# Transformer layer with forgetting attention, RMS norms and gated feed-forward

A Trainium2 kernel in raw Bass, and a series of changes to it. Each change is traced through the code, then its result is given.

The kernel runs one queue per engine and orders the engines with explicit semaphores. SP loads weights in units, two buffers deep; ACT and the vector engine split each unit into a high and a low part (`w_hi`, `w_lo`), and PE forms each weight and attention product from three matmuls. While PE projects head `h`, the attention of head `h - 1` is interleaved into the sixteen slots of that chunk, with Pool supplying normalisation factors and the forget bias. Finished heads but the last are collected in `rows_flat` and copied into `act_hi`, the last goes there straight from `X[0]`, then the output projection, a gated feed-forward loop over `NP` column parts and the residual sums follow. The `G` and `X` banks in PSUM are handed over by counts such as `slot_done`, `bank_free`, `tr_lo` and `o_read`.

## The inputs

The reference program's inputs, by name, type and shape:

~~~text
x: float32 [1, 512, 2048]
mix_norm_g: float32 [1, 2048]
ffn_norm_g: float32 [1, 2048]
fox_w_in: float32 [1, 2048, 6160]
fox_b_f: float32 [1, 16]
fox_q_norm_g: float32 [1, 128]
fox_k_norm_g: float32 [1, 128]
fox_w_out: float32 [1, 2048, 2048]
pool_w: float32 [0, 4, 512, 512]
pool_b: float32 [0, 2048]
pool_scale: float32 [0, 2048]
ffn_w_gate_up: float32 [1, 2048, 11264]
ffn_w_down: float32 [1, 5632, 2048]
~~~

## The kernel

This version passes the check below. Parts that the changes do not touch are left out, as marked.

~~~python
from contextlib import ExitStack
import numpy as np
import concourse.bass as bass
from concourse import mybir
P = 128
F32 = mybir.dt.float32
F32R = mybir.dt.float32r
ALU = mybir.AluOpType
ACT = mybir.ActivationFunctionType
AX = mybir.AxisListType
EPS = 1e-6
NEG_INF = -1e30
BIG = 3.0e38
def encoder_layer(nc, x, mix_g, ffn_g, w_in, b_f, g_q, g_k, w_out, w_gu, w_down, y):
    S, D = x.shape
    NH = b_f.shape[1]
    HD = g_q.shape[1]
    FF = w_down.shape[0]
    NT = S // P
    KU = 4
    KG = D // (KU * P)
    NK = D // P
    CW = 512
    ND = D // CW
    NP = FF // CW
    QKV = 3 * HD
    assert NT == 4 and KG == 4 and ND == 4 and HD == P and S == CW and NH == 16 and FF % CW == 0
    U_OUT = KG * NH
    U_FFN = U_OUT + KG * ND
    U_LOOP = U_FFN + 8
    U_END = U_LOOP + 12 * (NP - 1)
    B_OUT, B_FFN = 4 * NH, 4 * NH + 4 * ND
    B_LOOP = B_FFN + 8
    B_END = B_LOOP + 24 * (NP - 1)
    OFF = [0, 128, 384, 768]
    SW = 1280
    dram_c = nc.dram_tensor("c_scratch", (NH, S), F32, kind="Internal").ap()
    ctx = ExitStack()
    with ctx:
        def sb(name, shape, dt=F32):
            return ctx.enter_context(nc.sbuf_tensor(name, shape, dt))
        def sem(name):
            return ctx.enter_context(nc.semaphore(name))
# ... lines 44 to 98 left out
        G = [ctx.enter_context(nc.psum_tensor(f"gemm{i}", [P, CW], F32)) for i in range(4)]
        X = [ctx.enter_context(nc.psum_tensor(f"aux{i}", [P, CW], F32)) for i in range(4)]
# ... lines 101 to 138 left out
        def landed(pair, j, in_proj):
            n = pair + j // 2 + 1
            return 48 * n if in_proj else 16 * n + 32 * (U_OUT // 2)
        def fixed(n):
            return isinstance(n, int)
        block = ctx.enter_context(nc.Block())
        @block.sync
        def _(sp):
            def load(pair, j, dst, src):
                if not (fixed(pair) and 2 * pair + j < 2):
                    sp.wait_ge(w_lo_done, 2 * (2 * pair + j - 1))
                sp.dma_start(dst, src).then_inc(w_ld[j % 2], 16)
# ... lines 151 to 154 left out
            def load_in(h, kg):
                for s in range(3):
                    load(2 * h, kg, w_raw[:, kg % 2, :, s * HD:(s + 1) * HD],
                         w_in_v[kg, :, :, s, bass.ts(h, HD)])
            def load_c(h):
                if not (fixed(h) and h == 0):
                    sp.wait_ge(bias_done, h)
                sp.dma_start(c_key[:], dram_c[bass.ds(h, 1), :].broadcast_to((P, S)))\
                    .then_inc(ckey_ld, 16)
# ... lines 164 to 189 left out
            def load_gate_up(pair, j0, p, first_col):
                for kg in range(KG):
                    load(pair, j0 + kg, w_raw[:, kg % 2], w_gu_v[kg][:, :, bass.ds(p * CW + first_col, CW)])
# ... lines 193 to 209 left out
            sp.wait_ge(y_stored, 16 * (ND - 1 + NT))
        def on_its_own(engine):
            engine.wait_ge(consts, 2)
        @block.gpsimd
        def _(pool):
            g = nc.gpsimd
            g.memset(ident[:], 0.0).then_inc(consts_step, 1)
            g.memset(causal[:], 1.0).then_inc(consts_step, 1)
            g.memset(neg_half[:], -0.5)
            pool.wait_ge(consts_step, 2)
            g.affine_select(out=ident[:], in_=ident[:], compare_op=ALU.not_equal, fill=1.0, base=0,
                            pattern=[[-1, P]], channel_multiplier=1).then_inc(consts, 1)
            g.affine_select(out=causal[:], in_=causal[:], compare_op=ALU.is_ge, fill=0.0, base=0,
                            pattern=[[1, S]], channel_multiplier=-1).then_inc(consts, 1)
            def inv_rms(n, in_sum, out):
                pool.wait_ge(sum_done, n + 1)
                g.tensor_scalar(mean_t[:], in_sum, 1.0 / D, EPS, ALU.mult, ALU.add).then_inc(rms_step, 1)
                pool.wait_ge(rms_step, 2 * n + 1)
                g.tensor_tensor(out, mean_t[:], neg_half[:], ALU.pow).then_inc(rms_step, 1)
                pool.wait_ge(rms_step, 2 * n + 2)
            def factors(h, t):
                n = NT * h + t
                on_its_own(pool)
                pool.wait_ge(ssqk_done, n + 1)
                g.tensor_scalar(mean_qk[:, t], ss_qk[:, t], rms_sq[:, t:t + 1], EPS,
                                ALU.mult, ALU.add).then_inc(fac_step, 1)
                on_its_own(pool)
                pool.wait_ge(fac_step, 2 * n + 1)
                g.tensor_tensor(inv_qk[:, t], mean_qk[:, t], neg_half[:, 0:2], ALU.pow)\
                    .then_inc(fac_step, 1)
                on_its_own(pool)
                pool.wait_ge(fac_step, 2 * n + 2)
                g.tensor_scalar(fac_qk[:, t], inv_qk[:, t], rms_x[:, t:t + 1], None, ALU.mult)\
                    .then_inc(fac_done, 1)
            def bias(h):
                on_its_own(pool)
                if not (fixed(h) and h == 0):
                    pool.wait_ge(max_done, NT * h)
                pool.wait_ge(ckey_ld, 16 * (h + 1))
                g.tensor_copy(c_query[:], c_cols[:, :, bass.ds(h, 1)].rearrange("p t o -> p (t o)"))\
                    .then_inc(bias_step, 1)
                on_its_own(pool)
                pool.wait_ge(bias_step, 2 * h + 1)
                for i in range(NT):
                    last = g.tensor_scalar(bias_t[:, OFF[i]:OFF[i] + P * (i + 1)],
                                           c_key[:, 0:P * (i + 1)], -1.0, c_query[:, i:i + 1],
                                           ALU.mult, ALU.add)
                last.then_inc(bias_step, 1)
                on_its_own(pool)
                pool.wait_ge(bias_step, 2 * h + 2)
                for i in range(NT):
                    dg = bias_t[:, OFF[i] + P * i:OFF[i] + P * (i + 1)]
                    last = g.affine_select(out=dg, in_=dg, compare_op=ALU.is_ge, fill=NEG_INF, base=0,
                                           pattern=[[-1, P]], channel_multiplier=1)
                last.then_inc(bias_done, 1)
            inv_rms(0, ss_sum[:], rms_x[:])
            g.tensor_tensor(mean_t[:], rms_x[:], rms_x[:], ALU.mult).then_inc(rms_step, 1)
            pool.wait_ge(rms_step, 3)
            g.tensor_scalar(rms_sq[:], mean_t[:], 1.0 / HD, None, ALU.mult).then_inc(rms_done, 1)
            pool.wait_ge(rms_done, 1)
            for t in range(3):
                factors(0, t)
            factors(0, 3)
            pool.wait_ge(ccol_read, 1)
            bias(0)
            bias(1)
            for t in range(3):
                factors(1, t)
            with pool.Fori(2, NH) as h:
                factors(h - 1, 3)
                bias(h)
                for t in range(3):
                    factors(h, t)
            factors(NH - 1, 3)
            pool.wait_ge(sum_done, 2)
            g.tensor_scalar(mean_t[:], ss_sum[:], 1.0 / D, EPS, ALU.mult, ALU.add).then_inc(rms_step, 1)
            pool.wait_ge(rms_step, 4)
            g.tensor_tensor(rms_x[:], mean_t[:], neg_half[:], ALU.pow).then_inc(rms_done, 1)
            pool.wait_ge(rms2_done, 1)
            def scale_silu(p, j):
                pool.wait_ge(silu_done, 4 * p + j + 1)
                g.tensor_tensor(silu_t[:, j], silu_t[:, j], rms2_b[:], ALU.mult).then_inc(silu_scaled, 1)
            with pool.Fori(0, NP) as p:
                for j in range(4):
                    scale_silu(p, j)
        @block.tensor
        def _(pe):
            mm = nc.tensor.matmul
            def three(out, a_hi, a_lo, b_hi, b_lo, first, last):
                mm(out, a_hi, b_hi, start=first, stop=False)
                mm(out, a_hi, b_lo, start=False, stop=False)
                return mm(out, a_lo, b_hi, start=False, stop=last)
            def wait_unit(pair, j):
                pe.wait_ge(w_lo_done, 2 * (2 * pair + j) + 2)
            def rows_slot(bank, j, k0, t, first, last, width=CW, src_hi=act_hi, src_lo=act_lo):
                for k in range(KU):
                    i = three(bank[:, 0:width],
                              src_hi[:, k0 + k, bass.ts(t, P)], src_lo[:, k0 + k, bass.ts(t, P)],
                              w_hi[:, j % 2, k, 0:width], w_lo[:, j % 2, k, 0:width],
                              first and k == 0, last and k == KU - 1)
                i.then_inc(slot_done, 1)
            def cols_slot(bank, j, k0, f, first, last):
                for k in range(KU):
                    i = three(bank[:, :],
                              w_hi[:, j % 2, k, bass.ts(f, P)], w_lo[:, j % 2, k, bass.ts(f, P)],
                              act_hi[:, k0 + k, :], act_lo[:, k0 + k, :],
                              first and k == 0, last and k == KU - 1)
                i.then_inc(slot_done, 1)
            def transpose_rows(n0, kg):
                for i in range(KU):
                    if n0 + KU * kg + i >= KU:
                        pe.wait_ge(tr_lo, n0 + KU * kg + i - KU + 1)
                    for t in range(NT):
                        last = nc.tensor.transpose(X[i][:, bass.ts(t, P)], rows[:, kg, t, bass.ts(i, P)],
                                                   ident[:])
                    last.then_inc(tr_done, 1)
            def qk_transpose(h, t):
                if t == 0 and not (fixed(h) and h == 0):
                    pe.wait_ge(o_read, h)
                pe.wait_ge(qk_norm, NT * h + t + 1)
                nc.tensor.transpose(X[0][:, bass.ts(t, P)], qk_raw[:, t, 0:HD], ident[:])
                i = nc.tensor.transpose(X[1][:, bass.ts(t, P)], qk_raw[:, t, HD:2 * HD], ident[:])
                if t == NT - 1:
                    i.then_inc(qk_tr, 1)
            def scores(h):
                pe.wait_ge(qk_lo, 2 * h + 2)
                dst = [X[2][:, 0:128], X[2][:, 128:384], X[3][:, 0:384], X[0][:, 0:512]]
                for i in range(NT):
                    n = P * (i + 1)
                    last = three(dst[i], qT_hi[:, bass.ts(i, P)], qT_lo[:, bass.ts(i, P)],
                                 kT_hi[:, 0:n], kT_lo[:, 0:n], True, True)
                    if i > 0:
                        last.then_inc(score_done, 1)
            def prob_transpose(h):
                pe.wait_ge(prob_done, h + 1)
                for j, dst in enumerate((X[1][:, 0:512], X[2][:, 0:384], X[3][:, 0:256], X[3][:, 256:384])):
                    for i in range(j, NT):
                        last = nc.tensor.transpose(dst[:, bass.ts(i - j, P)],
                                                   prob[:, OFF[i] + P * j:OFF[i] + P * (j + 1)], ident[:])
                    if j != 2:
                        last.then_inc(pT_done, 1)
            def weighted_v(h):
                pe.wait_ge(pT_lo_done, 3 * h + 3)
                off = [0, 512, 896, 1152]
                for j in range(NT):
                    n = S - P * j
                    i = three(X[0][:, P * j:S], v_hi[:, j], v_lo[:, j],
                              pT_hi[:, off[j]:off[j] + n], pT_lo[:, off[j]:off[j] + n],
                              j == 0, j == NT - 1)
                i.then_inc(o_done, 1)
            ATTN = {0: [("qk", 0), ("qk", 1)], 1: [("qk", 2)], 2: [("qk", 3)], 4: [("scores",)],
                    9: [("prob",)], 11: [("v",)]}
            ATTN_LAST = {0: [("qk", 0), ("qk", 1)], 1: [("qk", 2)], 2: [("qk", 3)], 3: [("scores",)],
                         7: [("prob",)], 8: [("v",)]}
            def attention(plan, s, h):
                for piece in plan.get(s, ()):
                    if piece[0] == "qk":
                        qk_transpose(h, piece[1])
                    elif piece[0] == "scores":
                        scores(h)
                    elif piece[0] == "prob":
                        prob_transpose(h)
                    else:
                        weighted_v(h)
            def forget_sums():
# ... lines 375 to 388 left out
                i.then_inc(c_done, 1)
            def in_chunk(h, first=False, second=False):
                width = QKV + NH if first else QKV
                for kg in range(KG):
                    wait_unit(2 * h, kg)
                    for t in range(NT):
                        s = KG * kg + t
                        if kg == 0 and not first:
                            pe.wait_ge(bank_free, NT * (h - 1) + t + 1)
                        if first and t == 0:
                            pe.wait_ge(tr_lo, KU * kg + KU)
                        rows_slot(G[t], kg, KU * kg, t, kg == 0, kg == KG - 1, width)
                        if first and t == 1 and kg < KG - 1:
                            pe.wait_ge(x_ld[kg + 1], 16)
                            transpose_rows(0, kg + 1)
                        if second and s == 2:
                            forget_sums()
                        if second and s == 4:
                            pe.wait_ge(crow_read, 1)
                            pe.wait_ge(ccol_read, 1)
                        if not first:
                            attention(ATTN, s, h - 1)
# ... lines 411 to 435 left out
            def ffn_start(s):
# ... lines 437 to 439 left out
                if s == 6:
# ... lines 441 to 444 left out
                    mm(X[0][:], causal_r[:, P:2 * P], diag_lo.rearrange("p t c -> p (t c)"),
                       start=False, stop=True).then_inc(rms2_mm, 1)
                if s in (3, 7, 11):
                    pe.wait_ge(tr_lo, NK + KU * (s // 4 + 1) + KU)
            def ffn_chunk(banks, pair, j0, free=None, between=None):
                for kg in range(KG):
                    wait_unit(pair, j0 + kg)
                    for f in range(4):
                        if kg == 0 and free is not None:
                            pe.wait_ge(bank_free, free + f + 1)
                        cols_slot(banks[f], kg, KU * kg, f, kg == 0, kg == KG - 1)
                        if between:
                            between(KG * kg + f)
            def down_chunk(pair, j0, part, free):
                pe.wait_ge(hid_lo_done, 4 * part + 4)
                for d in range(ND):
                    wait_unit(pair, j0 + d)
                    for t in range(NT):
                        pe.wait_ge(bank_free, free + 4 * (d - 1) + t + 1)
                        rows_slot(X[t], d, 0, t, True, True, src_hi=hid_hi, src_lo=hid_lo)
            pe.wait_ge(tr_lo, NK + KU)
            ffn_chunk(G, U_FFN // 2, 0, B_FFN - 4, ffn_start)
# ... lines 467 to 476 left out
        def _(act):
            a = nc.scalar
            def split_hi(pair, j, half, in_proj=False, first=False):
                width = QKV if in_proj else CW
                if half == 0:
                    act.wait_ge(w_ld[j % 2], landed(pair, j, in_proj))
                    if not (fixed(pair) and 2 * pair + j < 2):
                        act.wait_ge(slot_done, 4 * (2 * pair + j - 1))
                k = slice(2 * half, 2 * half + 2)
                if first:
                    a.activation(w_hi[:, j % 2, k, QKV:QKV + NH],
                                 wf_raw[:, KU * j + 2 * half:KU * j + 2 * half + 2, :], ACT.Copy)
                a.activation(w_hi[:, j % 2, k, 0:width], w_raw[:, j % 2, k, 0:width], ACT.Copy)\
                    .then_inc(w_hi_done, 1)
            def load_small(dst, src):
                act.dma_start(dst, src).then_inc(small_ld, 16)
            load_small(gain_rows[0:NK, :], mix_g.rearrange("o (k p) -> (o k) p", p=P))
            load_small(gain_rows[NK:2 * NK, :], ffn_g.rearrange("o (k p) -> (o k) p", p=P))
            load_small(gain_rows[2 * NK:2 * NK + 1, :], g_q)
            load_small(gain_rows[2 * NK + 1:2 * NK + 2, :], g_k)
            load_small(b_f_all[:], b_f.broadcast_to((P, NH)))
            act.dma_start(wf_raw[:], w_in[:, 3 * D:3 * D + NH].rearrange("(k p) c -> p k c", p=P))\
                .then_inc(wf_ld, 16)
            def transposed_hi(n, kg, i):
                act.wait_ge(tr_done, n + KU * kg + i + 1)
                a.activation(act_hi[:, KU * kg + i, :], X[i][:], ACT.Copy,
                             scale=gain[:, n + KU * kg + i:n + KU * kg + i + 1]).then_inc(tr_hi, 1)
            def x_squares(d, t):
                if t == 0:
                    act.wait_ge(x_ld[d], 16)
                squares(NT * d + t, d, t)
            def x1_squares(d, t):
                act.wait_ge(bank_free, B_OUT + NT * d + t + 1)
                squares(NT * ND + NT * d + t, d, t)
            def squares(n, d, t):
                if n >= 2:
                    act.wait_ge(ssx_done, n - 1)
                a.activation(junk_act[:, n % 2], rows[:, d, t, :], ACT.Square, accum_out=ss_x[:, t, d:d + 1])\
                    .then_inc(ssx_done, 1)
            def evac(h, t):
                act.wait_ge(slot_done, 4 * (KG * h + KG - 1) + t + 1)
                a.activation(v_hi[:, t], G[t][:, 2 * HD:QKV], ACT.Copy, scale=rms_x[:, t:t + 1])
                a.activation(qk_raw[:, t, :], G[t][:, 0:2 * HD], ACT.Copy).then_inc(evac_act, 1)
            def qk_split(h):
                act.wait_ge(qk_tr, h + 1)
                a.activation(qT_hi, X[0][:], ACT.Copy, scale=gain_q[:]).then_inc(qk_hi, 1)
                a.activation(kT_hi, X[1][:], ACT.Copy, scale=gain[:, 2 * NK + 1:2 * NK + 2])\
                    .then_inc(qk_hi, 1)
            def exps(h):
                for i in range(NT):
                    act.wait_ge(max_done, NT * h + i + 1)
                    pr = prob[:, OFF[i]:OFF[i] + P * (i + 1)]
                    a.activation(pr, pr, ACT.Exp, bias=neg_max[:, i:i + 1], scale=-1.0,
                                 accum_out=p_sum[:, i:i + 1]).then_inc(exp_done, 1)
            def prob_split(h):
                for n, (bank, o, w) in enumerate(((X[1], 0, 512), (X[2], 512, 384), (X[3], 896, 384))):
                    act.wait_ge(pT_done, 3 * h + n + 1)
                    a.activation(pT_hi[:, o:o + w], bank[:, 0:w], ACT.Copy).then_inc(pT_hi_done, 1)
            def out_read(h):
                act.wait_ge(o_done, h + 1)
                a.activation(rows_flat[:, bass.ts(h, S)], X[0][:], ACT.Copy).then_inc(o_read, 1)
            def heads_hi(h0, n, u):
                act.wait_ge(slot_done, 4 * (u + 1))
                act.wait_ge(o_read, h0 + n)
                a.activation(act_hi[:, h0:h0 + n, :].rearrange("p h c -> p (h c)"),
                             rows_flat[:, h0 * S:(h0 + n) * S], ACT.Copy).then_inc(oT_hi_done, 1)
            def in_chunk(h, second=False, last=False):
                for s in range(16):
                    kg = s // 4
                    if s == 0:
                        evac(h - 1, 3)
                        if second:
                            act.wait_ge(zabs_done, 1)
                            a.activation(z_log[:], z_abs[:], ACT.Exp, scale=-1.0).then_inc(zexp_done, 1)
                            act.wait_ge(zexp_done, 1)
                            a.activation(z_abs[:], z_log[:], ACT.Ln, bias=1.0).then_inc(zlog_done, 1)
                    if s % 2 == 0:
                        split_hi(2 * h, kg + 1, s % 4 // 2, in_proj=not (last and kg == 3))
                    if s == 3:
                        if second:
                            act.wait_ge(c_done, 1)
                            a.activation(c_rows[:], X[2][0:NH, :], ACT.Copy).then_inc(crow_read, 1)
                        qk_split(h - 1)
                    if s == 6:
                        exps(h - 1)
                    if s == 10:
                        prob_split(h - 1)
                    if s == 12:
                        out_read(h - 1)
                    if last and s in (6, 9, 13):
                        g = {6: 0, 9: 1, 13: 2}[s]
                        heads_hi(4 * g, 2, KG * h + g)
                        heads_hi(4 * g + 2, 2, KG * h + g)
                    if s >= 13:
                        evac(h, s - 13)
            act.wait_ge(gain_T, 1)
            a.activation(gain[:], G[0][:, 0:2 * NK + 2], ACT.Copy).then_inc(gain_done, 1)
            act.wait_ge(gain_done, 1)
            a.activation(gain_q[:], gain[:, 2 * NK:2 * NK + 1], ACT.Copy, scale=float(HD) ** -0.5)
            act.wait_ge(wf_ld, 16)
            split_hi(0, 0, 0, in_proj=True, first=True)
            for i in range(KU):
                transposed_hi(0, 0, i)
            split_hi(0, 0, 1, in_proj=True, first=True)
            for kg in range(KG):
                if kg < KG - 1:
                    for i in range(KU):
                        transposed_hi(0, kg + 1, i)
                for half in range(2):
                    split_hi(0, kg + 1, half, in_proj=True, first=kg < KG - 1)
                for t in range(NT):
                    x_squares(kg, t)
            act.wait_ge(rms_done, 1)
            for t in range(3):
                evac(0, t)
            in_chunk(1, second=True)
            with act.Fori(2, NH - 1) as h:
                in_chunk(h)
            in_chunk(NH - 1, last=True)
            for d in range(ND):
                for s in range(16):
                    if s == 0 and d == 0:
                        evac(NH - 1, 3)
                    if s == 0 and d > 0:
                        x1_squares(d - 1, 3)
                    if s % 2 == 0:
                        split_hi(U_OUT // 2, KG * d + s // 4 + 1, s % 4 // 2)
                    if d == 0:
# ... lines 605 to 613 left out
                        if s == 10:
                            act.wait_ge(o_done, NH)
                            a.activation(act_hi[:, NH - 1, :], X[0][:], ACT.Copy).then_inc(oT_hi_done, 1)
                    if d == ND - 1 and s in (6, 10, 14):
                        for i in range(KU):
                            transposed_hi(NK, s // 4 - 1, i)
                    if s >= 13:
                        x1_squares(d, s - 13)
            def silu(p, j, free):
                act.wait_ge(bank_free, free + j + 1)
                a.activation(silu_t[:, j], silu_t[:, j], ACT.Silu).then_inc(silu_done, 1)
            def hidden_hi(j, free):
                act.wait_ge(bank_free, free + j + 1)
                a.activation(hid_hi[:, j], hid_raw[:, j % 2], ACT.Copy).then_inc(hid_hi_done, 1)
            def gate0(s):
                if s == 0:
                    x1_squares(ND - 1, 3)
                if s == 2:
                    for i in range(KU):
                        transposed_hi(NK, 3, i)
                if s == 7:
                    act.wait_ge(rms2_mm, 1)
                    a.activation(rms2_b[:], X[0][:], ACT.Copy).then_inc(rms2_done, 1)
                if s >= 13:
                    silu(0, s - 13, B_FFN)
            def chunk(pair, j0, before):
                for s in range(16):
                    before(s)
                    if s % 2 == 0:
                        split_hi(pair, j0 + s // 4 + 1, s % 4 // 2)
            def up0(s):
                if s == 0:
                    silu(0, 3, B_FFN)
                if s >= 13:
                    hidden_hi(s - 13, B_LOOP - 4)
            chunk(U_FFN // 2, 0, gate0)
            chunk(U_FFN // 2, 4, up0)
            with act.Fori(1, NP) as p:
                pair = 6 * (p - 1) + U_LOOP // 2
                b0 = 24 * (p - 1) + B_LOOP
                def gate(s):
                    if s == 0:
                        hidden_hi(3, b0 - 4)
                    if s >= 13:
                        silu(p, s - 13, b0)
                def down(s):
                    if s == 0:
                        silu(p, 3, b0)
                def up(s):
                    if s >= 13:
                        hidden_hi(s - 13, b0 + 20)
# ... lines 665 to 668 left out
            for j in range(1, ND):
                for half in range(2):
                    split_hi(U_END // 2, j, half)
        @block.vector
        def _(dve):
            v = nc.vector
            def split_lo(pair, j, half, width=CW, first=False):
                dve.wait_ge(w_hi_done, 2 * (2 * pair + j) + half + 1)
                k = slice(2 * half, 2 * half + 2)
                if first:
                    cols = slice(QKV, QKV + NH)
                    v.tensor_tensor(w_lo[:, j % 2, k, cols],
                                    wf_raw[:, KU * j + 2 * half:KU * j + 2 * half + 2, :],
                                    f32(w_hi[:, j % 2, k, cols]), ALU.subtract)
                v.tensor_tensor(w_lo[:, j % 2, k, 0:width], w_raw[:, j % 2, k, 0:width],
                                f32(w_hi[:, j % 2, k, 0:width]), ALU.subtract).then_inc(w_lo_done, 1)
            def scaled_lo(out, src, scale, hi):
                return v.scalar_tensor_tensor(out, src, scale, f32(hi), ALU.mult, ALU.subtract)
            def transposed_lo(n, kg, i):
                k = KU * kg + i
                dve.wait_ge(tr_hi, n + k + 1)
                scaled_lo(act_lo[:, k, :], X[i][:], gain[:, n + k:n + k + 1], act_hi[:, k, :])\
                    .then_inc(tr_lo, 1)
            def row_sums(n):
                dve.wait_ge(ssx_done, NT * ND * (n + 1))
                v.tensor_reduce(ss_sum[:], ss_x[:], AX.X, ALU.add).then_inc(sum_done, 1)
            def evac(h, t, first=False):
                dve.wait_ge(evac_act, NT * h + t + 1)
                if first:
                    v.scalar_tensor_tensor(z[:, t], G[t][:, QKV:QKV + NH], rms_x[:, t:t + 1], b_f_all[:],
                                           ALU.mult, ALU.add).then_inc(z_done, 1)
                scaled_lo(v_lo[:, t], G[t][:, 2 * HD:QKV], rms_x[:, t:t + 1], v_hi[:, t])\
                    .then_inc(bank_free, 1)
                if not (fixed(h) and NT * h + t == 0):
                    dve.wait_ge(ssqk_done, NT * h + t)
                for s in range(2):
                    qk = qk_raw[:, t, s * HD:(s + 1) * HD]
                    last = v.tensor_tensor_reduce(out=junk_dve[:, s], in0=qk, in1=qk, scale=1.0, scalar=0.0,
                                                  op0=ALU.mult, op1=ALU.add, accum_out=ss_qk[:, t, s:s + 1])
                last.then_inc(ssqk_done, 1)
            def normalise_qk(h, t):
                dve.wait_ge(fac_done, NT * h + t + 1)
                for s in range(2):
                    qk = qk_raw[:, t, s * HD:(s + 1) * HD]
                    last = v.tensor_scalar(qk, qk, fac_qk[:, t, s:s + 1], None, ALU.mult)
                last.then_inc(qk_norm, 1)
            def qk_split(h):
                dve.wait_ge(qk_hi, 2 * h + 1)
                scaled_lo(qT_lo, X[0][:], gain_q[:], qT_hi).then_inc(qk_lo, 1)
                dve.wait_ge(qk_hi, 2 * h + 2)
                scaled_lo(kT_lo, X[1][:], gain[:, 2 * NK + 1:2 * NK + 2], kT_hi).then_inc(qk_lo, 1)
            def biased_scores(h):
                on_its_own(dve)
                dve.wait_ge(bias_done, h + 1)
                src = [X[2][:, 0:128], X[2][:, 128:384], X[3][:, 0:384], X[0][:, 0:512]]
                for i in range(NT):
                    if i != 1:
                        on_its_own(dve)
                        dve.wait_ge(score_done, 3 * h + max(i, 1))
                    c = slice(OFF[i], OFF[i] + P * (i + 1))
                    v.tensor_tensor_reduce(out=prob[:, c], in0=src[i], in1=bias_t[:, c], scale=-1.0,
                                           scalar=BIG, op0=ALU.add, op1=ALU.min,
                                           accum_out=neg_max[:, i:i + 1]).then_inc(max_done, 1)
            def normalise_prob(h):
                dve.wait_ge(exp_done, NT * h + NT)
                v.reciprocal(p_inv[:], p_sum[:]).then_inc(inv_done, 1)
                dve.wait_ge(inv_done, h + 1)
                for i in range(NT):
                    pr = prob[:, OFF[i]:OFF[i] + P * (i + 1)]
                    last = v.tensor_scalar(pr, pr, p_inv[:, i:i + 1], None, ALU.mult)
                last.then_inc(prob_done, 1)
            def prob_split(h):
                for n, (bank, o, w) in enumerate(((X[1], 0, 512), (X[2], 512, 384), (X[3], 896, 384))):
                    dve.wait_ge(pT_hi_done, 3 * h + n + 1)
                    v.tensor_tensor(pT_lo[:, o:o + w], bank[:, 0:w], f32(pT_hi[:, o:o + w]), ALU.subtract)\
                        .then_inc(pT_lo_done, 1)
            heads_split = [0]
            def heads_lo(h0, n):
                heads_split[0] += 1
                dve.wait_ge(oT_hi_done, heads_split[0])
                v.tensor_tensor(act_lo[:, h0:h0 + n, :].rearrange("p h c -> p (h c)"),
                                rows_flat[:, h0 * S:(h0 + n) * S],
                                f32(act_hi[:, h0:h0 + n, :]).rearrange("p h c -> p (h c)"),
                                ALU.subtract).then_inc(oT_lo_done, 1)
            def log_forget():
                dve.wait_ge(z_done, NT)
                v.scalar_tensor_tensor(z_abs[:], z[:], -1.0, z[:], ALU.mult, ALU.max).then_inc(zabs_done, 1)
                dve.wait_ge(zlog_done, 1)
                v.scalar_tensor_tensor(logf[:], z[:], 0.0, z_abs[:], ALU.min, ALU.subtract)\
                    .then_inc(logf_done, 1)
                dve.wait_ge(logf_done, 1)
                v.tensor_copy(logf_hi[:], logf[:]).then_inc(logf_hi_done, 1)
                dve.wait_ge(logf_hi_done, 1)
                v.tensor_tensor(logf_lo[:], logf[:], f32(logf_hi[:]), ALU.subtract).then_inc(logf_split, 1)
            def in_chunk(h, second=False, last=False):
                for s in range(16):
                    kg = s // 4
                    if s == 0:
                        normalise_qk(h - 1, 2)
                        evac(h - 1, 3, first=second)
                        if second:
                            log_forget()
                    if s % 2 == 0:
                        split_lo(2 * h, kg + 1, s % 4 // 2, CW if last and kg == 3 else QKV)
                    if s == 0:
                        normalise_qk(h - 1, 3)
                    if s == 3:
                        if second:
                            dve.wait_ge(c_done, 2)
                            v.tensor_copy(c_cols[:].rearrange("p t h -> p (t h)"), X[3][:, 0:NT * NH])\
                                .then_inc(ccol_read, 1)
                        qk_split(h - 1)
                    if s == 5:
                        biased_scores(h - 1)
                    if s == 8:
                        normalise_prob(h - 1)
                    if s == 10:
                        prob_split(h - 1)
                    if last and s in (6, 9, 13):
                        g = {6: 0, 9: 1, 13: 2}[s]
                        heads_lo(4 * g, 2)
                        heads_lo(4 * g + 2, 2)
                    if s >= 13:
                        evac(h, s - 13)
                    if s >= 14:
                        normalise_qk(h, s - 14)
            dve.wait_ge(consts, 2)
            v.tensor_copy(causal_r[:], causal[:]).then_inc(causal_done, 1)
            split_lo(0, 0, 0, QKV, first=True)
            for i in range(KU):
                transposed_lo(0, 0, i)
            split_lo(0, 0, 1, QKV, first=True)
            for kg in range(KG):
                if kg < KG - 1:
                    for i in range(KU):
                        transposed_lo(0, kg + 1, i)
                for half in range(2):
                    split_lo(0, kg + 1, half, QKV, first=kg < KG - 1)
            row_sums(0)
            for t in range(3):
                evac(0, t, first=True)
                if t > 0:
                    normalise_qk(0, t - 1)
            in_chunk(1, second=True)
            with dve.Fori(2, NH - 1) as h:
                in_chunk(h)
            in_chunk(NH - 1, last=True)
            def x1_add(d, t):
                if t == 0:
                    dve.wait_ge(x_ld[d], 32)
                dve.wait_ge(slot_done, 4 * (U_OUT + KG * d + KG - 1) + t + 1)
                v.tensor_tensor(rows[:, d, t, :], G[t][:], rows[:, d, t, :], ALU.add).then_inc(bank_free, 1)
            for d in range(ND):
                for s in range(16):
                    if s == 0 and d == 0:
                        normalise_qk(NH - 1, 2)
                        evac(NH - 1, 3)
                    if s == 0 and d > 0:
                        x1_add(d - 1, 3)
                    if s % 2 == 0:
                        split_lo(U_OUT // 2, KG * d + s // 4 + 1, s % 4 // 2)
                    if d == 0:
                        if s == 0:
# ... lines 832 to 835 left out
                        if s == 2:
                            qk_split(NH - 1)
                        if s == 4:
                            biased_scores(NH - 1)
                        if s == 6:
                            normalise_prob(NH - 1)
                        if s == 8:
                            prob_split(NH - 1)
                        if s == 10:
                            dve.wait_ge(oT_hi_done, 9)
                            v.tensor_tensor(act_lo[:, NH - 1, :], X[0][:], f32(act_hi[:, NH - 1, :]),
                                            ALU.subtract).then_inc(oT_lo_done, 1)
                    if d == ND - 1 and s in (6, 10, 14):
                        for i in range(KU):
                            transposed_lo(NK, s // 4 - 1, i)
                    if s >= 13:
                        x1_add(d, s - 13)
            def gate_read(pair, j0, j):
                dve.wait_ge(slot_done, 4 * (2 * pair + j0 + 3) + j + 1)
                v.tensor_tensor(silu_t[:, j], G[j][:], rms2_b[:], ALU.mult).then_inc(bank_free, 1)
            def up_read(pair, j0, p, j):
                if not (fixed(p) and 4 * p + j < 2):
                    dve.wait_ge(hid_lo_done, 4 * p + j - 1)
                dve.wait_ge(silu_scaled, 4 * p + j + 1)
                dve.wait_ge(slot_done, 4 * (2 * pair + j0 + 3) + j + 1)
                v.tensor_tensor(hid_raw[:, j % 2], X[j][:], silu_t[:, j], ALU.mult).then_inc(bank_free, 1)
            def hidden_lo(p, j):
                dve.wait_ge(hid_hi_done, 4 * p + j + 1)
                v.tensor_tensor(hid_lo[:, j], hid_raw[:, j % 2], f32(hid_hi[:, j]), ALU.subtract)\
                    .then_inc(hid_lo_done, 1)
            def down_add(pair, j0, d, t):
                dve.wait_ge(slot_done, 4 * (2 * pair + j0 + d) + t + 1)
                v.tensor_tensor(rows[:, d, t, :], X[t][:], rows[:, d, t, :], ALU.add).then_inc(bank_free, 1)
            def chunk(pair, j0, before):
                for s in range(16):
                    before(s)
                    if s % 2 == 0:
                        split_lo(pair, j0 + s // 4 + 1, s % 4 // 2)
            def gate0(s):
                if s == 0:
                    x1_add(ND - 1, 3)
                if s == 2:
                    for i in range(KU):
                        transposed_lo(NK, 3, i)
# ... lines 880 to 894 left out
            def up0(s):
                if s == 0:
                    gate_read(U_FFN // 2, 0, 3)
                if s >= 13:
                    up_read(U_FFN // 2, 4, 0, s - 13)
                    if s >= 14:
                        hidden_lo(0, s - 14)
# ... lines 902 to 905 left out
                def gate(s):
                    if s == 0:
                        hidden_lo(p - 1, 2)
                        up_read(pair, -4, p - 1, 3)
                    if s == 1:
                        hidden_lo(p - 1, 3)
                    if s >= 13:
                        gate_read(pair, 0, s - 13)
                def down(s):
                    if s == 0:
                        gate_read(pair, 0, 3)
                    else:
                        down_add(pair, 4, (s - 1) // 4, (s - 1) % 4)
                def up(s):
                    if s == 0:
                        down_add(pair, 4, 3, 3)
                    if s >= 13:
                        up_read(pair, 8, p, s - 13)
                        if s >= 14:
                            hidden_lo(p, s - 14)
# ... lines 926 to 931 left out
            for d in range(ND):
                if d < ND - 1:
                    split_lo(U_END // 2, d + 1, 0)
                    split_lo(U_END // 2, d + 1, 1)
                for t in range(NT):
                    down_add(U_END // 2, 0, d, t)
_INS = ["x", "mix_norm_g", "ffn_norm_g", "fox_w_in", "fox_b_f", "fox_q_norm_g", "fox_k_norm_g",
        "fox_w_out", "ffn_w_gate_up", "ffn_w_down"]
def kernel(**inputs):
# ... lines 941 to 944 left out
    for name in _INS:
# ... lines 946 to 949 left out
        aps[name] = nc.dram_tensor(f"in_{name}", a.shape, mybir.dt.from_np(a.dtype),
                                   kind="ExternalInput").ap()
    shape = arrays["in_x"].shape
    y = nc.dram_tensor("out_y", shape, F32, kind="ExternalOutput").ap()
# ... lines 954 to 957 left out
~~~

## The check

Each version is built for the chip and then run in the instruction-level simulator with its race detector on. The run must end, and the outputs must be finite and agree with the reference within bounds. A version can fail by a data race (a PSUM bank conflict among them), a semaphore race, a deadlock, NaN or inf, wrong values, a read of memory that it has not written, or a refusal by the build. The simulator fills memory that was never written with NaN and refuses most reads of bytes that still belong to an earlier tile.

## Change 1, to the kernel above

~~~diff
--- before.py
+++ after.py
@@ -537,7 +537,6 @@
                 a.activation(rows_flat[:, bass.ts(h, S)], X[0][:], ACT.Copy).then_inc(o_read, 1)
             def heads_hi(h0, n, u):
                 act.wait_ge(slot_done, 4 * (u + 1))
-                act.wait_ge(o_read, h0 + n)
                 a.activation(act_hi[:, h0:h0 + n, :].rearrange("p h c -> p (h c)"),
                              rows_flat[:, h0 * S:(h0 + n) * S], ACT.Copy).then_inc(oT_hi_done, 1)
             def in_chunk(h, second=False, last=False):
@@ -854,8 +853,6 @@
                 dve.wait_ge(slot_done, 4 * (2 * pair + j0 + 3) + j + 1)
                 v.tensor_tensor(silu_t[:, j], G[j][:], rms2_b[:], ALU.mult).then_inc(bank_free, 1)
             def up_read(pair, j0, p, j):
-                if not (fixed(p) and 4 * p + j < 2):
-                    dve.wait_ge(hid_lo_done, 4 * p + j - 1)
                 dve.wait_ge(silu_scaled, 4 * p + j + 1)
                 dve.wait_ge(slot_done, 4 * (2 * pair + j0 + 3) + j + 1)
                 v.tensor_tensor(hid_raw[:, j % 2], X[j][:], silu_t[:, j], ALU.mult).then_inc(bank_free, 1)
~~~

The change removes the `o_read` wait from `heads_hi` and the `hid_lo_done` wait from `up_read`. Two things are to be checked: whether every `out_read` write to the `rows_flat` heads that `heads_hi` copies, the latest head included, is complete when its remaining `slot_done` wait passes, and whether `hidden_lo` has finished reading `hid_raw[:, j % 2]` before `up_read` overwrites that half.

On ACT, `out_read(h)` writes head `h` of `rows_flat` at `s == 12` of `in_chunk(h + 1)` and raises `o_read` to `h + 1`. What still orders `heads_hi` goes through PE: `qk_transpose(14, 0)`, after the first slot of unit 60, waits for `o_read` 14, and later slots raise `slot_done`. The printed calls wait for units 60, 61 and 62 to finish, so heads 0 to 11 are covered.

Head 15 is the ninth `oT_hi_done` and comes from `X[0]`, so two further counts carry heads 12 to 14. Their `act_hi` blocks are last read by unit 63, whose fourth slot they await by the pattern of the printed calls. `out_read(14)` makes `o_read` 15, which PE, in the printed code, awaits only in `qk_transpose(15, 0)`, after that slot. Issue order on ACT is not completion, so the copy of head 14 races with its write.

`up_read(0, 2)` holds a second fault: it overwrites half 0 with no semaphore from `hidden_lo(0, 0)`. The feed-forward part runs after the head copies, so `rows_flat` is met first.

Verdict: it fails with a data race.

Result: the version failed with a data race.

~~~text
RaceCondition: Single-core race (core 0)
READ(rows) without proper synchronization with prior op WRITE(rows) which is Activation instruction #454, but this READ is only synchronized with Activation instructions through #452.
Prior Instruction I-4220 : ACT Activation wait:S[o_done]>=15 out=[dt.float32@rows_set+7168:[[8192, 128], [1, 512]]] in=[dt.float32@aux0_set:[[512, 128], [1, 512]], 0, 1, 0] func=ActivationFunctionType.Copy  update:S[o_read]++1
Current Instruction I-4244 : ACT Activation wait:S[slot_done]>=256 out=[dt.float32r@act_hi_set+7168:[[8192, 128], [1, 512]]] in=[dt.float32@rows_set+7168:[[8192, 128], [1, 512]], 0, 1, 0] func=ActivationFunctionType.Copy  update:S[oT_hi_done]++1
~~~

## Change 2, to the kernel above

~~~diff
--- before.py
+++ after.py
@@ -854,8 +854,6 @@
                 dve.wait_ge(slot_done, 4 * (2 * pair + j0 + 3) + j + 1)
                 v.tensor_tensor(silu_t[:, j], G[j][:], rms2_b[:], ALU.mult).then_inc(bank_free, 1)
             def up_read(pair, j0, p, j):
-                if not (fixed(p) and 4 * p + j < 2):
-                    dve.wait_ge(hid_lo_done, 4 * p + j - 1)
                 dve.wait_ge(silu_scaled, 4 * p + j + 1)
                 dve.wait_ge(slot_done, 4 * (2 * pair + j0 + 3) + j + 1)
                 v.tensor_tensor(hid_raw[:, j % 2], X[j][:], silu_t[:, j], ALU.mult).then_inc(bank_free, 1)
~~~

The change removes from `up_read` the wait on `hid_lo_done` that preceded its write to `hid_raw`. Two things are to be checked: whether the ACT read of `hid_raw[:, j % 2]` in `hidden_hi` is complete before `up_read` rewrites that half, and whether the earlier `hidden_lo` read of the same half is ordered before that write on the vector engine.

`hidden_hi` on ACT copies `hid_raw[:, j % 2]` and raises `hid_hi_done` on completion. `up_read(0, 2)` is the first call to reuse half 0, and it stands on the vector queue behind `hidden_lo(0, 0)`, whose wait for `hid_hi_done` 1 must pass first. The ACT read is therefore complete.

`hidden_lo(0, 0)` reads half 0 at `s == 14` of `up0` and raises `hid_lo_done` to 1. At `s == 15`, `up_read(0, 2)` writes half 0 after waiting for `silu_scaled` 3 and the third slot of unit 87, neither of which depends on that read. The `split_lo` between them waits for a `split_hi` that ACT issues after `hidden_hi` for `j` 1, which awaited `bank_free` 86 from `up_read(0, 1)`. That chain ends one instruction ahead of `hidden_lo(0, 0)`.

The write thus races with the read. On a chip the `split_lo` in between would likely suffice: the Trainium skill's page "VectorE: DVE Perf Modes" reports that one intervening op removed even the stale reads after a write that it measured. On the vector engine the detector demands a wait or an explicit drain.

Verdict: it fails with a data race.

Result: the version failed with a data race.

~~~text
RaceCondition: Single-core race (core 0)
WRITE(qk_raw) without proper synchronization with prior op READ(qk_raw) which is DVE instruction #1005, but this WRITE is only synchronized with DVE instructions through #1004.
Prior Instruction I-5312 : DVE TensorTensor wait:S[hid_hi_done]>=1 out=[dt.float32r@work_r_set+2048:[[5632, 128], [1, 512]]] in=[dt.float32@qk_raw_set:[[1024, 128], [1, 512]], dt.float32@work_r_set:[[5632, 128], [1, 512]]] op=AluOpType.subtract  update:S[hid_lo_done]++1
Current Instruction I-5317 : DVE TensorTensor wait:S[slot_done]>=351 out=[dt.float32@qk_raw_set:[[1024, 128], [1, 512]]] in=[dt.float32@aux2_set:[[512, 128], [1, 512]], dt.float32@work_set+1024:[[2560, 128], [1, 512]]] op=AluOpType.mult  update:S[bank_free]++1
~~~

## Change 3, to the kernel above

~~~diff
--- before.py
+++ after.py
@@ -794,16 +794,16 @@
                         normalise_qk(h, s - 14)
             dve.wait_ge(consts, 2)
             v.tensor_copy(causal_r[:], causal[:]).then_inc(causal_done, 1)
-            split_lo(0, 0, 0, QKV, first=True)
-            for i in range(KU):
-                transposed_lo(0, 0, i)
-            split_lo(0, 0, 1, QKV, first=True)
+            for half in range(2):
+                transposed_lo(0, 0, 2 * half)
+                transposed_lo(0, 0, 2 * half + 1)
+                split_lo(0, 0, half, QKV, first=True)
             for kg in range(KG):
+                for half in range(2):
+                    split_lo(0, kg + 1, half, QKV, first=kg < KG - 1)
                 if kg < KG - 1:
                     for i in range(KU):
                         transposed_lo(0, kg + 1, i)
-                for half in range(2):
-                    split_lo(0, kg + 1, half, QKV, first=kg < KG - 1)
             row_sums(0)
             for t in range(3):
                 evac(0, t, first=True)
~~~

The change reorders the vector engine's prologue, interleaving the first `transposed_lo` and `split_lo` calls and then putting each group's `split_lo` calls before its `transposed_lo` calls. Two things are to be checked: whether the `w_hi_done` count each `split_lo` awaits is reachable without a later `tr_lo` increment, and whether the `w_lo_done` and `tr_lo` counts still stand for the tiles that `wait_unit` and `transpose_rows` assume.

For group 0, ACT issues `split_hi(0, 0, 0)`, four `transposed_hi` and `split_hi(0, 0, 1)`; the first fill of `X[0]` to `X[3]` needs no `tr_lo`, since `n0 + KU * kg + i >= KU` is false. In the loop, `split_lo(0, kg + 1, half)` needs `w_hi_done` up to `2 * kg + 4`. For `kg` below 3, ACT gets there after the transposes of group `kg + 1`, for which PE needs `tr_lo` up to `4 * kg + 4` and `w_lo_done` `2 * kg + 2`. Both counts belong to group `kg`, already ahead on the vector queue. From `kg` 1 on, `split_hi` also awaits `4 * kg` slots, those of units 0 to `kg - 1`; at `kg` 3 that is 12 slots. SP loads unit `kg + 1`, from unit 2 on, after `w_lo_done` `2 * kg`, which is also ahead. No circle closes.

The sixteen `transposed_lo` calls keep blocks 0 to 15 in order, and the `split_lo` calls keep units 0 to 4 in order, half 0 before half 1. So `w_lo_done` `2 * kg + 2` still means units 0 to `kg`. In `transpose_rows(0, kg + 1)`, `tr_lo` `4 * kg + i + 1` still means that `X[i]` has been read by both engines, because `transposed_lo` itself waits for `tr_hi`.

Verdict: it passes the check.

Result: the version passed the check.

## Change 4, to the kernel above

~~~diff
--- before.py
+++ after.py
@@ -229,11 +229,9 @@
                 pool.wait_ge(rms_step, 2 * n + 2)
             def factors(h, t):
                 n = NT * h + t
-                on_its_own(pool)
                 pool.wait_ge(ssqk_done, n + 1)
                 g.tensor_scalar(mean_qk[:, t], ss_qk[:, t], rms_sq[:, t:t + 1], EPS,
                                 ALU.mult, ALU.add).then_inc(fac_step, 1)
-                on_its_own(pool)
                 pool.wait_ge(fac_step, 2 * n + 1)
                 g.tensor_tensor(inv_qk[:, t], mean_qk[:, t], neg_half[:, 0:2], ALU.pow)\
                     .then_inc(fac_step, 1)
~~~

The change removes the first two of the three `on_its_own(pool)` calls in `factors`, leaving the `ssqk_done` and `fac_step` waits. Two things are to be checked: whether the `ssqk_done` wait alone builds and holds back the write of `mean_qk` until `ss_qk` is complete, and whether the `fac_step` wait alone does so for the `pow` that reads `mean_qk` and `neg_half`.

In `evac`, the vector engine writes both columns of `ss_qk[:, t]` and its `last.then_inc(ssqk_done, 1)` counts once per tile, so tile `n = NT * h + t` raises the count to `n + 1`. `pool.wait_ge(ssqk_done, n + 1)` now stands directly ahead of the `tensor_scalar` that reads them. `scale_silu` has the same form inside its `Fori`: a wait on a loop-dependent count, then the Pool instruction. The other operand, `rms_sq`, was awaited with `pool.wait_ge(rms_done, 1)`. The first place holds.

`fac_step` rises twice per tile, and Pool waited for `2 * n` in the previous tile, so `2 * n + 1` can only come from this `tensor_scalar`. The Trainium skill's page "GPSIMD Engine Reference" states that such a completion needs the writes of all eight cores landed. Each core runs its queue in order, and the `neg_half` memset is earlier on it, so that completion covers the memset as well as `mean_qk`. The form is that of the first place, so it builds; both inputs of the `pow` are complete, and removing waits cannot block anything.

Verdict: it passes the check.

Result: the version passed the check.
